# A change to a kernel

A Trainium2 kernel in Tile. Each change is traced through the code before it is run; then its result is given, and at the end why.

## The inputs

From the reference program:

~~~python
D_MODEL = 1024
BATCH = 1
SEQ = 256
DEPTH = 2
D_MIX = D_MODEL
D_RG = D_MIX // 2
RG_BLOCKS = 8
RG_BLOCK_W = D_RG // RG_BLOCKS
CONV_W = 4
RG_C = 8.0
GLA_HEADS = 4
GLA_VD = D_MIX - D_RG
GLA_KD = GLA_VD // 2
GLA_DK = GLA_KD // GLA_HEADS
GLA_DV = GLA_VD // GLA_HEADS
GLA_RANK = 16
GLA_TAU = 16.0
GLA_CHUNK = 64
D_IN = 2 * D_RG + 2 * GLA_KD + 2 * GLA_VD + GLA_RANK
D_FF = 2816
N_EXPERTS = 8
TOP_K = 2
N_DENSE = (DEPTH + 1) // 2
N_MOE = DEPTH // 2
EPS = 1e-6
DEPTH_2 = 1
GRID_W = 64
CTX_LEN = 256
HEAD_DIM = 64
A_HEADS = 4
R_HEADS = 4
R_DK = 64
R_DV = 128
A_QK = A_HEADS * 2 * HEAD_DIM
A_V = A_HEADS * 2 * HEAD_DIM
R_QK = R_HEADS * R_DK
R_V = R_HEADS * R_DV
D_IN_2 = 2 * A_QK + A_V + 2 * R_QK + 2 * R_V
D_MIX_2 = A_V + R_V
Q_BLOCK = 128
RET_CHUNK = 128
ROPE_BASE = 10000.0
N_EXPERTS_2 = 64
N_GROUPS = 8
TOPK_GROUPS = 4
TOP_K_2 = 8
D_EXPERT = D_MODEL // 4
D_SHARED = D_MODEL // 4
ROUTED_SCALE = 2.5
MOE_BLOCK = 128
NORM_EPS = 1e-6
_drawn_inputs = setup_inputs
def setup_inputs(seed=0):
    out = dict(first_inputs(seed))
    for name, value in second_inputs(seed + 1).items():
        if name != "x":
            out[name + "_2"] = value
    return out
def setup_inputs(seed=0):
    import zlib
    import numpy as np
    out = dict(_drawn_inputs(seed))
    spreads = {}
    factors = {'rg_ba': 31.975,
     'rg_bx': 6.36,
     'lambda_q2_2': 3.128,
     'lambda_k2_2': 8.0,
     'dattn_norm_g_2': 3.303,
     'ret_norm_g_2': 3.69}
    for name, (base, spread) in spreads.items():
        noise = np.random.default_rng([zlib.crc32(name.encode()), seed]).standard_normal(out[name].shape)
        drawn = base * np.exp(spread * noise) if base else spread * noise
        out[name] = __import__('jax').numpy.asarray(drawn.astype(out[name].dtype))
    for name, factor in factors.items():
        out[name] = (out[name] * factor).astype(out[name].dtype)
    return out
~~~

## The kernel

This version passes the check below. Parts that the changes do not touch are left out, as marked.

~~~python
import numpy as np
from contextlib import ExitStack
import concourse.bass as bass
import concourse.tile as tile
from concourse import mybir
F32 = mybir.dt.float32
F32R = mybir.dt.float32r
I32 = mybir.dt.int32
U32 = mybir.dt.uint32
AF = mybir.ActivationFunctionType
OP = mybir.AluOpType
AX = mybir.AxisListType
PSUM = bass.MemoryType.PSUM
EPS = 1e-6
BIG = 1.0e6
NBIG = 1.0e30
N1 = 8
N2 = 64
NU = 11
NSTAT = 2
# ... lines 21 to 28 stand in the diff
EARLY = (2, 2, 2)
PAR = {}
def _cols():
    o = 0
    for name, n in (("c", 8), ("c2", 8), ("cc", 8), ("g1", 8), ("g2", 8), ("mix0", 8), ("ffn0", 8),
                    ("mix1", 8), ("ffn1", 8), ("cw0", 16), ("cw1", 16), ("cb0", 4), ("cb1", 4),
                    ("rb0", 8), ("rb1", 8), ("lam", 8), ("ret", 4), ("retb", 8), ("bg0", 2), ("bg1", 2),
                    ("gn0", 1), ("gn1", 1), ("dg", 1), ("rg", 1), ("rbias", 64)):
# ... lines 37 to 41 left out
def _ccols():
    o = 0
    for name, n in (("id", 128), ("tri", 128), ("ones", 128), ("iota", 128), ("causal", 64), ("lt8", 64),
                    ("sel", 384), ("pm", 4), ("cap", 64)):
# ... lines 46 to 71 left out
def _consts2():
# ... lines 73 to 76 left out
    parts = [np.maximum(rel, 0.0), np.maximum(-rel, 0.0), (rel >= 0) * 0.125, (rel <= 0) * 0.125, qi]
    return np.concatenate(parts, 1).astype(np.float32)
def _rope():
# ... lines 80 to 87 left out
    cc = np.stack([c, c], 2).reshape(256, 64)
    ss = np.stack([-s, s], 2).reshape(256, 64)
# ... lines 90 to 105 left out
def layout(I):
    I = {k: np.asarray(v) for k, v in I.items()}
    A = {}
    A["x"] = I["x"].reshape(256, 1024)
    A["xc"] = I["ctx_2"].reshape(256, 1024)
    def ada(w):
        return w.reshape(8, 128, 3, 2048).transpose(2, 0, 1, 3).reshape(24, 128, 2048)
# ... lines 113 to 185 left out
class Ring:
    def __init__(self, k):
        self.k, self.order, self.at = k, [], 0
        self.ready, self.raw, self.gran, self.half, self.hold = [], [], [], None, False
        self.busy = 0
    def add(self, srcs, split=True):
        self.order += [(s, split) for s in srcs]
    def load(self):
        src, split = self.order[self.at]
# ... lines 195 to 200 left out
    def ahead(self, n):
        while len(self.ready) + len(self.raw) + (self.half is not None) < n and self.at < len(self.order):
            self.load()
    def pull(self, eng=None):
# ... lines 205 to 210 left out
        w, split = self.ready.pop(0)
# ... lines 212 to 220 left out
        for _, split in self.ready + self.order[self.at:self.at + 4]:
# ... lines 222 to 225 left out
    def early(self, n, raws, eng=None, hold=None):
        hold = self.hold if hold is None else hold
# ... lines 228 to 251 left out
class K:
    def __init__(self, ctx, tc, I, out, dbg=None, stop=None):
        self.ctx, self.tc, self.nc, self.I, self.out = ctx, tc, tc.nc, I, out
        self.dbg, self.stop = dbg or {}, stop
        nc = tc.nc
        self.V, self.S, self.G, self.T = nc.vector, nc.scalar, nc.gpsimd, nc.tensor
        ctx.enter_context(tc.manual_schedule())
        self.sb = ctx.enter_context(tc.tile_pool(name="sb", bufs=1))
        self.fillers = []
        self.prep = []
    def pool(self, name, space=None):
        kw = dict(space=space) if space is not None else {}
        return self.tc.tile_pool(name=name, bufs=1, reuse_waits="tile", **kw)
# ... lines 265 to 267 left out
    def c(self, name):
        lo, hi = CST[name]
        return self.cst[:, lo:hi]
# ... lines 271 to 273 left out
    def split(self, w, eng=None):
# ... lines 275 to 277 left out
        (eng or self.V).tensor_tensor(out=lo, in0=w, in1=hi.bitcast(F32), op=OP.subtract)
# ... lines 279 to 286 left out
    def fill(self, n=1):
        other = 1 if n < 99 else 99
        while self.fillers and (n > 0 and self.ring.can_get() if self.fillers[0][0] else other > 0):
            weights, f = self.fillers.pop(0)
            f()
            n -= weights
            other -= not weights
    def setup(self, pp):
        nc, sb, V, S = self.nc, self.sb, self.V, self.S
        I = self.I
# ... lines 297 to 317 left out
        self.ones = self.c("ones")
# ... lines 319 to 323 left out
        V.tensor_scalar(out=nv, in0=v, scalar1=-1.0, scalar2=None, op0=OP.mult)
        V.tensor_tensor(out=al, in0=v, in1=nv, op=OP.max)
        S.activation(out=e, in_=al, func=AF.Exp, scale=-1.0)
        V.tensor_scalar(out=a, in0=e, scalar1=2.0, scalar2=None, op0=OP.add)
        V.reciprocal(out=s, in_=a)
        V.tensor_tensor(out=s, in0=s, in1=e, op=OP.mult)
        V.tensor_tensor(out=s2, in0=s, in1=s, op=OP.mult)
        V.tensor_scalar(out=a, in0=s2, scalar1=1.0 / 17, scalar2=1.0 / 15, op0=OP.mult, op1=OP.add)
# ... lines 332 to 334 left out
        V.tensor_tensor(out=a, in0=a, in1=s, op=OP.mult)
        V.tensor_scalar(out=m, in0=nv, scalar1=0.0, scalar2=None, op0=OP.max)
        self.sp = sb.tile([128, n], F32, name="sp")
        V.scalar_tensor_tensor(out=self.sp, in0=a, scalar=2.0, in1=m, op0=OP.mult, op1=OP.add)
        self.sp2 = sb.tile([128, 8], F32, name="sp2")
        V.tensor_scalar(out=self.sp2, in0=self.sp[:, :8], scalar1=2.0, scalar2=None, op0=OP.mult)
        self.nsp4 = sb.tile([128, 8], F32, name="nsp4")
        V.tensor_scalar(out=self.nsp4, in0=self.sp[:, :8], scalar1=-4.0, scalar2=None, op0=OP.mult)
        self.lg = sb.tile([128, 12], F32, name="lg")
        V.tensor_scalar(out=self.lg, in0=self.sp[:, 8:20], scalar1=-1.0, scalar2=None, op0=OP.mult)
        self.rbh = sb.tile([128, 16], F32, name="rbh")
        lo = PAR["rb0"][0]
        V.tensor_scalar(out=self.rbh, in0=self.par[:, lo:lo + 16], scalar1=0.5, scalar2=None, op0=OP.mult)
        self.gnh = sb.tile([128, 4], F32, name="gnh")
        lo = PAR["gn0"][0]
        V.tensor_scalar(out=self.gnh[:, 0:2], in0=self.par[:, lo:lo + 2], scalar1=0.5, scalar2=None, op0=OP.mult)
        V.tensor_scalar(out=self.gnh[:, 2:3], in0=self.p("dg"), scalar1=0.8, scalar2=None, op0=OP.mult)
        V.tensor_scalar(out=self.gnh[:, 3:4], in0=self.p("rg"), scalar1=0.5, scalar2=None, op0=OP.mult)
        pr = pp.tile([128, 2, 64], F32, name="lpr")
        V.tensor_tensor(out=pr, in0=lq[:, 0:2], in1=lq[:, 2:4], op=OP.mult)
        l2 = pp.tile([128, 2], F32, name="l2")
        V.reduce_sum(out=l2, in_=pr, axis=AX.X)
        S.activation(out=l2, in_=l2, func=AF.Exp)
        self.nlam = sb.tile([128, 1], F32, name="nlam")
        V.tensor_tensor(out=self.nlam, in0=l2[:, 1:2], in1=l2[:, 0:1], op=OP.subtract)
        lam_init = 0.8 - 0.6 * float(np.exp(-0.3 * 0))
        V.tensor_scalar(out=self.nlam, in0=self.nlam, scalar1=-lam_init, scalar2=None, op0=OP.add)
    def ada_start(self, l):
        sb = self.sb
# ... lines 364 to 369 left out
        T = self.T
# ... lines 371 to 384 left out
    def ada_cols(self, st, b, al):
        T, V, sb = self.T, self.V, self.sb
# ... lines 387 to 394 left out
        if b == 0:
# ... lines 396 to 399 left out
            if st["modc"] is not None:
                st["Ac"] = sb.tile([128, 8], F32, name="Ac")
                V.scalar_tensor_tensor(out=st["Ac"], in0=st["modc"][:, 8:16], scalar=1.0, in1=self.p(nm), op0=OP.add, op1=OP.mult)
# ... lines 403 to 416 left out
    def ada_jobs(self, st, bs, ps, tag=("a", 1), tag2=("t", 1)):
        def al(shape, tag=tag):
            return ps.tile(shape, F32, name="ada", tag=tag[0], bufs=tag[1])
        def al2(shape):
            return al(shape, tag2)
        jobs, rest = [], []
# ... lines 423 to 435 left out
    def msq(self):
        return self.sb.tile([128, 8], F32, name="msq", tag="msq", bufs=4)
    def norm(self, x, xn, ss=None, junk=None):
        V, S = self.V, self.S
        v = self.msq()
        if ss is None:
            ss = self.msq()
            sq = xn if junk is None else junk
            S.activation(out=sq[:, 0], in_=x[:, 0], func=AF.Square, scale=1.0 / 32, accum_out=ss[:, 0:1])
            V.scalar_tensor_tensor(out=sq[:, 1], in0=x[:, 1], scalar=1.0 / 1024, in1=x[:, 1], op0=OP.mult, op1=OP.mult, accum_out=ss[:, 1:2])
            V.tensor_scalar(out=v[:, 0:2], in0=ss[:, 0:2], scalar1=EPS, scalar2=None, op0=OP.add)
        else:
            V.scalar_tensor_tensor(out=v[:, 0:2], in0=ss[:, 0:4:2], scalar=EPS, in1=ss[:, 1:4:2], op0=OP.add, op1=OP.add)
        r = self.rms(v[:, 0:2], 2)
        self.ring.early(1, 0)
        self.scaled(x, xn, r)
    def scaled(self, x, xn, r):
        V, S = self.V, self.S
        S.activation(out=xn[:, 0, 0:512], in_=x[:, 0, 0:512], func=AF.Copy, scale=r[:, 0:1])
        V.tensor_scalar(out=xn[:, 1], in0=x[:, 1], scalar1=r[:, 1:2], scalar2=None, op0=OP.mult)
        S.activation(out=xn[:, 0, 512:1024], in_=x[:, 0, 512:1024], func=AF.Copy, scale=r[:, 0:1])
    def act_tiles(self):
        hi = self.sb.tile([128, 8, 256], F32R, name="acth", tag="acth", bufs=2)
        lo = self.sb.tile([128, 8, 256], F32R, name="actl", tag="actl", bufs=2)
        return hi, lo
    def put(self, ps, A, B, hi, lo, on_act):
        V, S = self.V, self.S
# ... lines 463 to 471 left out
    def flip_xn(self, xn, ps, tags, dp):
        tag, bufs = tags[dp]
        b = ps.tile([128, 2, 256], F32, name="tps", tag=tag, bufs=bufs)
        for t in range(2):
            for k in range(2):
                d = 2 * dp + k
                self.T.transpose(b[:, k, 128 * t:128 * t + 128], xn[:, t, 128 * d:128 * d + 128], self.ident)
        return b
    def to_T(self, xn, A, B, ps, tags, banks=None):
        hi, lo = self.act_tiles()
        V, S = self.V, self.S
# ... lines 483 to 494 left out
        def parts(dp):
            c = slice(2 * dp, 2 * dp + 2)
            S.copy(hi[:, c], tt[dp])
            V.tensor_tensor(out=lo[:, c], in0=tt[dp], in1=hi[:, c].bitcast(F32), op=OP.subtract)
# ... lines 499 to 509 left out
    def proj_T(self, h, ps, w2s=None, after=()):
# ... lines 511 to 524 left out
        for half in range(2):
# ... lines 526 to 532 left out
    def proj_tok256(self, h, ps, w2s, after=()):
# ... lines 534 to 546 left out
    def w_out(self, cat, y, gate, half, ss=None, after=()):
        for cc in range(2):
# ... lines 549 to 572 left out
    def add_gated(self, y, gate, t, cc, ss=None):
        V = self.V
        s = self.sb.tile([128, 512], F32, name="gty", tag="gty", bufs=1)
        V.tensor_tensor(out=s, in0=y, in1=gate[:, 512 * cc:512 * cc + 512], op=OP.mult)
        xs = self.x[:, t, 512 * cc:512 * cc + 512]
        V.tensor_tensor(out=xs, in0=xs, in1=s, op=OP.add)
        if ss is not None:
            self.S.activation(out=y, in_=xs, func=AF.Square, scale=1.0 / 32, accum_out=ss[:, 2 * t + cc:2 * t + cc + 1])
    def mixer(self, l, st, h, jobs):
        nc, V, S, T, sb, I = self.nc, self.V, self.S, self.T, self.sb, self.I
        flat = "p a b -> p (a b)"
        with self.pool("mx") as mp, self.pool("mxp", PSUM) as ps:
# ... lines 585 to 603 left out
            fl = mp.tile([128, 128], F32R, name="fl")
# ... lines 605 to 622 left out
            for ct in range(4):
                S.activation(out=u[:, ct], in_=up[:, ct, 0:256], func=AF.Identity,
                             scale=cw[:, ct:ct + 1], bias=cb[:, ct:ct + 1])
# ... lines 626 to 686 left out
            for kk in range(2):
                for ct in range(4):
                    S.activation(out=th[kk][:, ct], in_=gb[2 * kk + ct // 2][:, ct % 2], func=AF.Tanh, scale=0.5,
                                 bias=self.rbh[:, 8 * l + 4 * kk + ct:8 * l + 4 * kk + ct + 1])
# ... lines 691 to 706 left out
            for ct in range(4):
                S.activation(out=a[:, ct], in_=th[0][:, ct], func=AF.Exp, scale=self.nsp4[:, 4 * l + ct:4 * l + ct + 1],
                             bias=self.nsp4[:, 4 * l + ct:4 * l + ct + 1])
            for ct in range(4):
                S.activation(out=th[0][:, ct], in_=th[0][:, ct], func=AF.Tanh, scale=self.sp2[:, 4 * l + ct:4 * l + ct + 1],
                             bias=self.sp2[:, 4 * l + ct:4 * l + ct + 1])
# ... lines 713 to 783 left out
            half = [[a[:, 4 * i:4 * i + 4] for a in cat] for i in range(2)]
            self.w_out(half[0], y, st["gm"], 0)
            self.heads_T(ps, sg, self.gnh[:, l:l + 1], half[1], "t", 1)
            ss = self.msq()
# ... lines 788 to 792 left out
        return ss
    def head_norm(self, sq, po, sg, mult=True):
        V = self.V
        ss = self.sb.tile([128, 8], F32, name="hss", tag="hss", bufs=1)
        V.reduce_sum(out=ss, in_=sq.rearrange("p t (a b) -> p (t a) b", a=4), axis=AX.X)
        v = self.msq()
        V.tensor_scalar(out=v, in0=ss, scalar1=1.0 / 128, scalar2=EPS, op0=OP.mult, op1=OP.add)
# ... lines 800 to 803 left out
        for t in range(2):
            src = sg[:, t] if mult else po[t]
            V.tensor_tensor(out=sg[:, t].rearrange("p (a b) -> p a b", a=4), in0=src.rearrange("p (a b) -> p a b", a=4),
                            in1=r[:, 4 * t:4 * t + 4].unsqueeze(2).broadcast_to([128, 4, 128]), op=OP.mult)
    def heads_T(self, ps, src, gain, cat, tag, bufs):
        V, S, T = self.V, self.S, self.T
        for j in range(2):
            b = ps.tile([128, 2, 256], F32, name="hT", tag=tag, bufs=bufs)
            for i in range(2):
                for t in range(2):
                    c = 2 * j + i
                    T.transpose(b[:, i, 128 * t:128 * t + 128], src[:, t, 128 * c:128 * c + 128], self.ident)
            hi, lo = cat[0][:, 2 * j:2 * j + 2], cat[1][:, 2 * j:2 * j + 2]
            S.activation(out=hi, in_=b, func=AF.Copy, scale=gain)
# ... lines 818 to 824 stand in the diff
        def second(u, G):
            b = ps.tile([128, 2, 2, 128], F32, name="gT", tag="t", bufs=tbufs)
            for f in range(2):
                for t in range(2):
                    T.transpose(b[:, f, t], G[t][:, 128 * f:128 * f + 128], self.ident)
            gh = pool.tile([128, 2, 256], F32R, name="gh", tag="gh", bufs=min(2, nu))
            gl = pool.tile([128, 2, 256], F32R, name="glo", tag="glo", bufs=min(2, nu))
            bf = b.rearrange("p f t k -> p f (t k)")
            S.copy(gh, bf)
            V.tensor_tensor(out=gl, in0=bf, in1=gh.bitcast(F32), op=OP.subtract)
            def mul(t, cc, f, w2):
                self.mm3(y[t][cc], (gh[:, f, 128 * t:128 * t + 128], gl[:, f, 128 * t:128 * t + 128]),
                         (w2[0][:, 512 * cc:512 * cc + 512], w2[1][:, 512 * cc:512 * cc + 512]),
                         u == 0 and f == 0, u == nu - 1 and f == 1)
# ... lines 839 to 844 left out
            return mul if u == nu - 1 else go
        for u in range(nu):
            hb = [ps.tile([128, 512], F32, name="fh", tag="h", bufs=2) for _ in range(2)]
            go = None
            for half in range(2):
                for g in range(2):
                    w2 = self.granule()
                    for k in range(2):
                        d = 4 * half + 2 * g + k
# ... lines 854 to 863 stand in the diff
                S.activation(out=s, in_=hb[t][:, 0:256], func=AF.Silu)
                gt = pool.tile([128, 256], F32, name="G", tag="G", bufs=2 * min(2, nu))
                V.tensor_tensor(out=gt, in0=s, in1=hb[t][:, 256:512], op=OP.mult)
                G.append(gt)
            if go is not None:
                go()
            pend = (u, G)
            self.fill(nfill)
        yield
        mul = second(*pend)
        self.ring.hold = True
        ws = self.ring.granules(2)
        for t in range(2):
            for cc in range(2):
# ... lines 878 to 880 left out
                finish(t, cc, y[t][cc])
        self.ring.hold = False
    def gather_jobs(self, mp, ps, blocks, moe):
        V, S, T = self.V, self.S, self.T
        xnh, xnl, A, B, pos, gate = [moe[k] for k in ("xnh", "xnl", "A", "B", "pos", "gate")]
        nb = len(blocks)
        light = [len(blk) > 1 for blk in blocks]
        R = {}
# ... lines 889 to 894 left out
                        V.tensor_scalar(out=P[:, t, o:o + n], in0=self.c("iota")[:, :n], scalar1=pos[:, t, col:col + 1],
                                        scalar2=None, op0=OP.is_equal)
# ... lines 897 to 899 left out
        def turned():
# ... lines 901 to 908 left out
            gp = ps.tile([128, 2], F32, name="gp", tag="t", bufs=2)
# ... lines 910 to 919 left out
        def place():
            def tile(shape, dt, tag):
                return self.sb.tile(shape, dt, name="xe", tag=tag, bufs=2)
            c = [slice(128 * j, 128 * j + 128) for j in range(nb)]
            if all(light):
                a = tile([128, 8, 256], F32, "acth")
                R["x"], R["at"] = [a[:, :, c[j]] for j in range(nb)], [(a, None, slice(0, 128 * nb), slice(0, 128 * nb))]
            elif not any(light):
                hi, lo = self.act_tiles()
                R["x"], R["at"] = [(hi[:, :, c[j]], lo[:, :, c[j]]) for j in range(nb)], [(hi, lo, slice(0, 128 * nb), slice(0, 128 * nb))]
            else:
                a, w = tile([128, 8, 128], F32, "actl"), tile([128, 2, 8, 128], F32R, "acth")
                R["x"] = [a if light[j] else (w[:, 0], w[:, 1]) for j in range(nb)]
                R["at"] = [(a, None, slice(0, 128), c[j]) if light[j] else (w[:, 0], w[:, 1], slice(0, 128), c[j]) for j in range(nb)]
        def part(d):
# ... lines 935 to 937 left out
            for t in range(2):
                for xx in (xnh, xnl):
                    T.matmul(b, xx[:, t, 128 * d:128 * d + 128], R["P"][:, t, :n], start=i == 0, stop=i == 3,
                             skip_group_check=True)
                    i += 1
            last = R.pop("last", None)
            for hi, lo, to, c in R["at"]:
                if lo is not None:
                    R["last"] = self.put(b[:, c], A[:, d:d + 1], B[:, d:d + 1], hi[:, d, to], lo[:, d, to], True)
                elif nb == len(R["at"]) or d % 2 == 0:
                    V.tensor_scalar(out=hi[:, d, to], in0=b[:, c], scalar1=A[:, d:d + 1], scalar2=B[:, d:d + 1], op0=OP.mult, op1=OP.add)
                else:
                    S.activation(out=hi[:, d, to], in_=b[:, c], func=AF.Identity, bias=B[:, d:d + 1], scale=A[:, d:d + 1])
            if last is not None:
                last()
# ... lines 953 to 959 stand in the diff
        pend = None
        def slot():
            if urgent:
                urgent.pop(0)()
            elif prep:
                prep.pop(0)()
        def second(st):
            G, u, y = st["G"], st["u"], st["y"]
            def flip():
# ... lines 969 to 971 left out
                if st["light"]:
                    st["g"] = mp.tile([128, 2, 128], F32, name="ghf", tag="gh", bufs=2)
                    S.copy(st["g"], b)
                else:
                    gh = mp.tile([128, 2, 128], F32R, name="gh", tag="gh", bufs=2)
                    gl = mp.tile([128, 2, 128], F32R, name="glo", tag="glo", bufs=2)
                    S.copy(gh, b)
                    V.tensor_tensor(out=gl, in0=b, in1=gh.bitcast(F32), op=OP.subtract)
# ... lines 980 to 999 left out
        def scatter(st, last=False):
            y, PT, j = st["y"], st["R"]["PT"], st["j"]
# ... lines 1002 to 1004 left out
            for cc in range(2):
                c = slice(512 * cc, 512 * cc + 512)
                yg.append(self.sb.tile([128, 2, 256], F32, name="yg", tag="putt", bufs=3).rearrange("p a b -> p (a b)"))
                V.tensor_tensor(out=yg[cc], in0=y[cc], in1=moe["gf"][:, c], op=OP.mult)
                S.copy(yh[:, c], yg[cc])
            for cc in range(2):
                c = slice(512 * cc, 512 * cc + 512)
                V.tensor_tensor(out=yl[:, c], in0=yg[cc], in1=yh[:, c].bitcast(F32), op=OP.subtract)
            def job(cc, t):
                c = slice(512 * cc, 512 * cc + 512)
# ... lines 1015 to 1018 left out
                if last:
                    tail(t, cc, b)
            return [lambda cc=cc, t=t: job(cc, t) for cc in range(2) for t in range(2)]
        for gi, blocks in enumerate(groups):
            nxt = None
            while prep:
# ... lines 1025 to 1030 stand in the diff
                light = len(blk) > 1
                x = R["x"][j]
                y = [ps.tile([128, 512], F32, name="ey", tag="y", bufs=4) for _ in range(2)]
                for u in range(nu):
                    hb = ps.tile([128, 512], F32, name="eh", tag="h", bufs=2)
                    go = None
# ... lines 1037 to 1039 left out
                    for half in range(2):
                        if light:
                            w = [self.ring.get(), self.ring.get()]
                        for k in range(4):
                            d = 4 * half + k
# ... lines 1045 to 1054 left out
                            if nu == 1 and go is not None and light and not pend["light"] and d in HALF2:
# ... lines 1056 to 1060 left out
                    if nu == 1 and go is not None and not pend["light"]:
# ... lines 1062 to 1065 left out
                    V.scalar_tensor_tensor(out=G, in0=hb[:, 256:512], scalar=R["gs"][:, j:j + 1], in1=si, op0=OP.mult, op1=OP.mult)
                    if go is not None:
                        go()
                        if nu == 1:
                            self.ring.early(2, 0)
                        if pend["u"] == nu - 1:
                            urgent += scatter(pend)
                    pend = dict(G=G, u=u, y=y, light=light, R=R, j=j)
            R = nxt
        while urgent:
            urgent.pop(0)()
        flip, go = second(pend)
        flip()
        while prep:
            prep.pop(0)()
        go()
        for f in scatter(pend, True):
            f()
    def dense_fallback(self, n, src, gtab, moe, ps):
        tc, nc, V, S, T = self.tc, self.nc, self.V, self.S, self.T
        xnh, xnl, A, B, gf = [moe[k] for k in ("xnh", "xnl", "A", "B", "gf")]
        mm = T.matmul
        with self.pool("fb") as fp:
            h = self.sb.tile([128, 8, 256], F32, name="hfb", tag="acth", bufs=2)
            for dp in range(4):
                b = ps.tile([128, 2, 256], F32, name="fbt", tag="t", bufs=2)
                for k in range(2):
                    d = 2 * dp + k
                    for t in range(2):
                        o = b[:, k, 128 * t:128 * t + 128]
                        mm(o, xnh[:, t, 128 * d:128 * d + 128].bitcast(F32), self.ident, start=True, stop=False, skip_group_check=True)
                        mm(o, xnl[:, t, 128 * d:128 * d + 128].bitcast(F32), self.ident, start=False, stop=True, skip_group_check=True)
                    S.activation(out=h[:, d], in_=b[:, k], func=AF.Identity, bias=B[:, d:d + 1], scale=A[:, d:d + 1])
            ga = fp.tile([128, 2, 1], F32, name="ga")
            sh = fp.tile([128, 2, n], F32, name="gsh")
            w = fp.tile([128, 2048], F32, name="wfb")
            si = fp.tile([128, 256], F32, name="sfb")
            G = fp.tile([128, 2, 256], F32, name="Gfb")
            gT = fp.tile([128, 2, 128], F32, name="gTfb")
            with tc.For_i(0, n) as i:
                def load(k):
                    nc.sync.dma_start(w, src[bass.ds(i, 1), k].rearrange("o p n -> p (o n)"))
                V.tensor_copy(ga, gtab[:, :, 0:1])
                V.tensor_copy(sh[:, :, :n - 1], gtab[:, :, 1:])
                V.tensor_copy(gtab[:, :, :n - 1], sh[:, :, :n - 1])
                hb = [ps.tile([128, 512], F32, name="fbh", tag="h", bufs=2) for _ in range(2)]
                for half in range(2):
                    load(half)
                    for t in range(2):
                        for k in range(4):
                            d = 4 * half + k
# ... lines 1117 to 1131 left out
    def xn_parts(self, xn, xnh, xnl, t):
        self.S.copy(xnh[:, t], xn[:, t])
        self.V.tensor_tensor(out=xnl[:, t], in0=xn[:, t], in1=xnh[:, t].bitcast(F32), op=OP.subtract)
# ... lines 1135 to 1138 left out
        S, V, w = self.S, self.V, self.rw
# ... lines 1140 to 1142 left out
        V.tensor_tensor(out=wl, in0=w, in1=wh.bitcast(F32), op=OP.subtract)
        return wh, wl
    def router(self, rp, ps, wh, wl, n, h):
        S, V, T = self.S, self.V, self.T
        b = ps.tile([128, 512], F32, name="lgT", tag="t", bufs=2)
        for d in range(8):
            for i, (a, k) in enumerate(((wh, 0), (wh, 1), (wl, 0))):
# ... lines 1150 to 1152 left out
        S.copy(lT, b[:n, :256])
# ... lines 1154 to 1157 left out
    def rank8(self, rp, v):
        V = self.V
        s = [128, 2, 8, 8]
        o, e = v.unsqueeze(2).broadcast_to(s), v.unsqueeze(3).broadcast_to(s)
        gt = rp.tile(s, F32, name="rgt", tag="rgt", bufs=1)
        eq = rp.tile(s, F32, name="req", tag="req", bufs=1)
        V.tensor_tensor(out=gt, in0=o, in1=e, op=OP.is_gt)
        V.tensor_tensor(out=eq, in0=o, in1=e, op=OP.is_equal)
        lt = self.c("lt8").rearrange("p (a b) -> p a b", a=8)
        for t in range(2):
            V.tensor_tensor(out=eq[:, t], in0=eq[:, t], in1=lt, op=OP.mult)
        V.tensor_tensor(out=gt, in0=gt, in1=eq, op=OP.add)
        r = rp.tile([128, 2, 8], F32, name="rank8", tag="rank8", bufs=1)
        V.reduce_sum(out=r, in_=gt, axis=AX.X)
        return r
# ... lines 1173 to 1179 stand in the diff
            xnl = mp.tile([128, 2, 1024], F32R, name="xnl")
            gate = mp.tile([128, 2, 8], F32, name="gate")
            ov = mp.tile([128, 2, 8], F32, name="ov")
            pos = mp.tile([128, 2, 8], F32, name="pos")
# ... lines 1184 to 1201 stand in the diff
                b = ps.tile([128, 2, 8], F32, name="posp", tag="t", bufs=2)
                tri, ones = self.c("tri"), self.ones
# ... lines 1204 to 1209 stand in the diff
                    S.activation(out=gate[:, t], in_=lg[:, t], func=AF.Exp, bias=nm[:, t:t + 1])
                V.tensor_tensor(out=gate, in0=gate, in1=sel, op=OP.mult)
                s = rp.tile([128, 2], F32, name="gsum")
# ... lines 1213 to 1269 stand in the diff
        mm = T.matmul
        with self.pool("m2") as mp, self.pool("m2p", PSUM) as ps:
            self.fillers += jobs(ps)
            def bank(shape, tag):
                return ps.tile(shape, F32, name="ps_" + tag, tag=tag, bufs=dict(h=2, t=1, s=2, y=2, a=1)[tag])
# ... lines 1275 to 1278 left out
            def proj(hh, w2s, f1=None, f2=None):
                b = bank([128, 2, 256], "h")
                def then(f):
# ... lines 1282 to 1285 left out
                    self.fill(1)
# ... lines 1287 to 1289 left out
            self.ring.hold = True
# ... lines 1291 to 1300 left out
            xn = mp.tile([128, 2, 1024], F32, name="xn2", tag="rv")
# ... lines 1302 to 1341 left out
            ex = mp.tile([128, 8, 128], F32, name="ex", tag="pp")
# ... lines 1343 to 1362 left out
            units = [(hd, t) for hd in range(4) for t in range(2)]
# ... lines 1364 to 1477 left out
            def gate(j):
# ... lines 1479 to 1513 left out
            ss = self.msq()
# ... lines 1515 to 1517 left out
    def moe2(self, st, ss):
        nc, tc, V, S, T, I, sb = self.nc, self.tc, self.V, self.S, self.T, self.I, self.sb
        A, B, gf = st["A2"], st["B2"], st["gf"]
        with self.pool("me") as mp, self.pool("mep", PSUM) as ps, self.pool("eg") as gp:
            xnh = mp.tile([128, 2, 1024], F32R, name="xnh")
            xnl = mp.tile([128, 2, 1024], F32R, name="xnl")
            gate = mp.tile([128, 2, 64], F32, name="gate")
            pos = mp.tile([128, 2, 64], F32, name="pos")
            perm = mp.tile([64, 64], F32, name="perm")
            order = mp.tile([1, 64], I32, name="order")
            flag = mp.tile([1, 1], I32, name="flag")
            ident = self.ident
            with self.pool("sh") as sp, self.pool("rt") as rp:
                xn = self.sb.tile([128, 2, 1024], F32, name="xn", tag="acth", bufs=2)
# ... lines 1532 to 1542 left out
                sel = rp.tile(s3, F32, name="sel")
# ... lines 1544 to 1551 left out
                gm = rp.tile([128, 2, 8], F32, name="gm_")
# ... lines 1553 to 1581 left out
                V.reduce_sum(out=s, in_=sc, axis=AX.X)
# ... lines 1583 to 1587 left out
                dg = rp.tile([64, 64], F32, name="dgk")
# ... lines 1589 to 1591 left out
                key = rp.tile([64, 1], F32, name="key")
                def slots():
                    b = ps.tile([128, 512], F32, name="cntp", tag="t", bufs=2)
                    for t in range(2):
                        T.matmul(b[:64, 0:1], mk[:, t], self.ones[:, 0:1], start=t == 0, stop=t == 1, skip_group_check=True)
                    V.tensor_copy(cnt, b[:64, 0:1])
                    V.scalar_tensor_tensor(out=key, in0=cnt, scalar=64.0, in1=pm[:, 3:4], op0=OP.mult, op1=OP.add)
                    V.scalar_tensor_tensor(out=key, in0=pm[:, 2:3], scalar=BIG, in1=key, op0=OP.mult, op1=OP.add)
                    V.tensor_scalar(out=dg, in0=ident[:64, :64], scalar1=key, scalar2=None, op0=OP.mult)
                    b = ps.tile([128, 512], F32, name="posT", tag="t", bufs=2)
# ... lines 1602 to 1616 stand in the diff
                S.copy(gT, b[:64, 0:256])
                b = ps.tile([128, 512], F32, name="ordp", tag="t", bufs=2)
                T.matmul(b[0:1, 0:64], pm[:, 0:1], perm, start=True, stop=True, skip_group_check=True)
                T.matmul(b[0:1, 64:128], cnt, perm, start=True, stop=True, skip_group_check=True)
                V.tensor_copy(order, b[0:1, 0:64])
                fl = rp.tile([1, 64], F32, name="fl")
                V.tensor_tensor(out=fl, in0=b[0:1, 64:128], in1=self.c("cap")[0:1], op=OP.is_gt)
                self.xn_parts(xn, xnh, xnl, 1)
# ... lines 1625 to 1627 left out
                for i, a in enumerate((posT, gT)):
                    for t in range(2):
                        T.matmul(b[:, i, t], a[:, 128 * t:128 * t + 128], perm, start=True, stop=True, skip_group_check=True)
                V.tensor_scalar(out=pos, in0=b[:, 1], scalar1=0.0, scalar2=BIG, op0=OP.is_equal, op1=OP.mult)
                V.tensor_tensor(out=pos, in0=pos, in1=b[:, 0], op=OP.add)
                V.tensor_copy(gate, b[:, 1])
                groups = self.groups2()
                moe = dict(xnh=xnh, xnl=xnl, A=A, B=B, pos=pos, gate=gate, gf=gf)
                jobs, R = self.gather_jobs(gp, ps, groups[0], moe)
                jobs.pop(0)()
                f1 = rp.tile([1, 1], F32, name="f1")
                V.reduce_sum(out=f1, in_=fl, axis=AX.X)
                V.tensor_copy(flag, f1)
# ... lines 1641 to 1649 left out
            fl = nc.values_load(flag[0:1, 0:1], min_val=0, max_val=64)
            with tc.If(fl > 0):
                with self.pool("fg") as fp:
                    gtab = fp.tile([128, 2, N2], F32, name="gtab")
# ... lines 1654 to 1667 left out
            with self.pool("ex") as ep:
                fg = self.sb.tile([128, 1024], F32, name="fg", tag="gm", bufs=1)
                nc.gpsimd.dma_start(fg, I["fg"][1])
                sx = self.msq()
                def tail(t, cc, b):
                    xs, i = self.x[:, t, 512 * cc:512 * cc + 512], 2 * t + cc
                    S.activation(out=b, in_=xs, func=AF.Square, scale=1.0 / 32, accum_out=sx[:, i:i + 1])
                    V.tensor_tensor(out=xs, in0=xs, in1=fg[:, 512 * cc:512 * cc + 512], op=OP.mult)
# ... lines 1676 to 1695 left out
    def units(self, src, n, between=None):
        for u in range(n + 1):
            if u < n:
                self.ring.add(src(u)[0:2])
            if u > 0:
                self.ring.add(src(u - 1)[2:3])
            if between is not None and u < n:
                between(u)
    def moe2_tiles(self, fixed):
        I, nc = self.I, self.nc
        regs = {}
        def tile_of(k, i):
            def f():
                if k < NSTAT:
                    return I["we"][k, i]
                if k not in regs:
                    regs[k] = nc.sync.value_load(self.order[0:1, k:k + 1], min_val=0, max_val=N2 - 1)
                return I["we"][bass.ds(regs[k], 1), i].rearrange("o p n -> p (o n)")
# ... lines 1714 to 1726 left out
    def run(self):
        I = self.I
        self.ring = ring = Ring(self)
        with self.pool("sp") as pp:
            self.setup(pp)
        wd, wada, wm = I["wd"], I["wada"], I["wm"]
        def dense(o, n):
            ring.add([wd[o + i] for i in range(n)])
        def ada(l, b):
            return [wada[24 * l + 8 * b + d] for d in range(8)]
# ... lines 1737 to 1741 left out
        ring.add(ada(0, 0), split=False)
        extra = ada(0, 1) + ada(0, 2)
# ... lines 1744 to 1746 left out
        with self.pool("a0", PSUM) as ps, self.pool("n0") as np_:
            xn = np_.tile([128, 2, 1024], F32, name="xn")
            self.norm(self.x, xn)
            jobs = self.ada_jobs(st0, (0,), ps, ("a", 1), ("a", 1))
# ... lines 1751 to 1755 left out
            h = self.to_T(xn, st0["A1"], st0["B1"], ps, None, banks)
        ss = self.mixer(0, st0, h, lambda ps: self.ada_jobs(st0, (1, 2), ps))
# ... lines 1758 to 1761 left out
        extra = ada(1, 0)
        self.units(lambda u: [wd[FFN + 3 * u + i] for i in range(3)], NU,
                   lambda u: (ring.add(extra[:1], split=False), extra[:1] and extra.pop(0)))
        extra = ada(1, 1) + ada(1, 2)
        mixed(WIN[1], extra, PER)
        mixed(WOUT[1], extra, PERO)
        with self.pool("f0") as fp, self.pool("f0p", PSUM) as ps:
            with self.pool("n1") as np_:
                xn = np_.tile([128, 2, 1024], F32, name="xn")
                self.norm(self.x, xn, ss)
                h = self.to_T(xn, st0["A2"], st0["B2"], ps, [("y", 4)] * 4)
            self.fillers += self.ada_jobs(st1, (0,), ps)
            gf = st0["gf"]
            ss = self.msq()
            for _ in self.ffn(h, NU, ps, lambda t, cc, y: self.add_gated(y, gf, t, cc, ss), fp, 1, 1):
                pass
            self.dump("xf0", self.x)
            with self.pool("n2") as np_:
# ... lines 1780 to 1787 stand in the diff
            return
        extra = ada(2, 1) + ada(2, 2)
        mixed(WIN2, extra, (2, 2, 2, 2, 1, 1, 1, 1, 1, 1, 1, 1))
        dense(WOUT2, 4)
        st2 = self.ada_start(2)
        with self.pool("hc") as hp:
            hcf = hp.tile([128, 8, 256], F32, name="hcf")
            hc, sx, su = self.moe1(st1, st2, ss, hcf)
        self.units(lambda u: [wd[SHARED + i] for i in range(3)], 1)
        self.moe2_tiles(True)
        ss = self.mixer2(st2, lambda ps: self.ada_jobs(st2, (1, 2), ps), hc, sx, su)
        if self.stop == "xm2":
            return
        self.moe2(st2, ss)
    def dump_h(self, name, h):
        if name in self.dbg:
            t = self.sb.tile([128, 2048], F32, name="dmp", tag="ring", bufs=RING)
# ... lines 1805 to 1810 left out
    arrays, I = {}, {}
# ... lines 1812 to 1814 left out
        I[name] = nc.dram_tensor(f"in_{name}_dram", a.shape, mybir.dt.from_np(a.dtype), kind="ExternalInput").ap()
# ... lines 1816 to 1821 left out
~~~

## The check

Each version is built for the chip and then run in the instruction-level simulator with its race detector on. The run must end, and the outputs must be finite and agree with the reference within bounds. A version can fail by a data race, a semaphore race, a deadlock, NaN or inf, wrong values, a read of memory that it has not written, or a refusal by the build. The simulator fills memory that was never written with NaN and refuses most reads of bytes that still belong to an earlier tile. Tile gives a tile its slot at its first write; tiles of one tag take their slots in the order in which the code first writes them, while other ready work may be reordered; a deadlock over slots is found when the kernel is built. The race detector takes semaphore waits and drains, with what follows from them, as order. Queue order serves between TensorE's matmuls and transposes, except in the row-tile case below; on another engine it does not order a compute instruction's write after an earlier compute instruction's read, whatever the distance. It also counts as data races, when nothing orders them, two engines on one PSUM bank and 32-partition quadrant, reads included; two matmuls from different row tiles of one tiling mode into one bank and quadrant; and two Pool instructions in which different Q7 cores both read or both write the same 16 partitions, the cores being counted from each operand's start partition. A wait on an engine's compute instruction covers its earlier compute instructions. Most reads of SBUF or PSUM bytes last written under another tensor's name are refused, padding included.

## Change 1, to the kernel above

~~~diff
--- before.py
+++ after.py
@@ -21,8 +21,9 @@
 NHEAVY = 8
 RING = 7
 NSPLIT = 4
-MID = 2
+MID = (5, 6)
 EARLY2 = (3, 5)
+FILL1 = (3, 3)
 HALF2 = (5, 6)
 AHEAD = 5
 PER, PERO = (1, 1, 1, 2, 2, 2, 2, 2, 2, 1), (0, 0, 0, 0)
@@ -818,7 +819,7 @@
             f = "p a b -> p (a b)"
             V.scalar_tensor_tensor(out=lo.rearrange(f), in0=b.rearrange(f), scalar=gain,
                                    in1=hi.bitcast(F32).rearrange(f), op0=OP.mult, op1=OP.subtract)
-    def ffn(self, h, nu, ps, finish, pool, nfill, tbufs, mid=()):
+    def ffn(self, h, nu, ps, finish, pool, nfill, tbufs, mid={}):
         V, S, T = self.V, self.S, self.T
         y = [[ps.tile([128, 512], F32, name="fy", tag="y", bufs=4) for _ in range(2)] for _ in range(2)]
         pend = None
@@ -854,10 +855,10 @@
                         for t in range(2):
                             self.mm3(hb[t], (h[0][:, d, 128 * t:128 * t + 128], h[1][:, d, 128 * t:128 * t + 128]),
                                      (w2[0][:, 512 * k:512 * k + 512], w2[1][:, 512 * k:512 * k + 512]), d == 0, d == 7)
+                        if d in mid:
+                            mid[d]()
                     if half == 0 and g == 1 and pend is not None:
                         go = second(*pend)
-                    for f in mid[2 * half + g:2 * half + g + 1]:
-                        f()
             G = []
             for t in range(2):
                 s = pool.tile([128, 256], F32, name="si", tag="si", bufs=2)
@@ -953,7 +954,7 @@
             if d == 7 and "last" in R:
                 R.pop("last")()
         return [first] + [lambda d=d: part(d) for d in range(8)] + [turned], R
-    def experts(self, groups, nu, moe, gp, mp, ps, R, extra, tail):
+    def experts(self, groups, nu, moe, gp, mp, ps, R, extra, tail, lead=()):
         V, S, T = self.V, self.S, self.T
         mm = T.matmul
         urgent, prep = [], []
@@ -1025,6 +1026,8 @@
                 prep.pop(0)()
             if gi + 1 < len(groups):
                 prep, nxt = self.gather_jobs(gp, ps, groups[gi + 1], moe)
+                if gi == 0:
+                    prep = list(lead) + prep
             else:
                 prep = extra
             for j, blk in enumerate(blocks):
@@ -1173,7 +1176,7 @@
     def moe1(self, st, st2, ss, hcf):
         nc, tc, V, S, T, I = self.nc, self.tc, self.V, self.S, self.T, self.I
         A, B = st["A2"], st["B2"]
-        with self.pool("me") as mp, self.pool("mep", PSUM) as ps:
+        with self.pool("me") as mp, self.pool("mep", PSUM) as ps, self.pool("eg") as gp:
             self.ring.hold = True
             self.fillers += self.ada_jobs(st2, (0,), ps, ("y", 4), ("y", 4))
             xnh = mp.tile([128, 2, 1024], F32R, name="xnh")
@@ -1184,18 +1187,17 @@
             flag = mp.tile([1, 1], I32, name="flag")
             with self.pool("rt") as rp:
                 xn = rp.tile([128, 2, 1024], F32, name="xn")
+                self.norm(self.x, xn, ss)
                 wh, wl = self.router_parts(rp, 8)
-                self.norm(self.x, xn, ss)
-                self.fill(3)
+                self.fill(FILL1[0])
                 h = self.to_T(xn, A, B, ps, [("y", 4)] * 4)
-                xc = rp.tile([128, 2, 1024], F32, name="xc")
+                xc = self.sb.tile([128, 2, 1024], F32, name="xc", tag="acth", bufs=2)
                 nc.gpsimd.dma_start(xc, I["xc"].rearrange("(t p) d -> p t d", p=128))
                 lgp = self.router(rp, ps, wh, wl, 8, h)
-                for t in range(2):
-                    self.xn_parts(xn, xnh, xnl, t)
+                self.xn_parts(xn, xnh, xnl, 0)
                 lg = rp.tile([128, 2, 8], F32, name="lg")
                 S.copy(lg, lgp)
-                self.fill(3)
+                self.fill(FILL1[1])
                 rank = self.rank8(rp, lg)
                 sel = rp.tile([128, 2, 8], F32, name="sel")
                 V.tensor_scalar(out=sel, in0=rank, scalar1=2.0, scalar2=None, op0=OP.is_lt)
@@ -1204,6 +1206,18 @@
                 T.matmul(b[:, 0], tri, sel[:, 0], start=True, stop=True, skip_group_check=True)
                 T.matmul(b[:, 1], ones, sel[:, 0], start=True, stop=False, skip_group_check=True)
                 T.matmul(b[:, 1], tri, sel[:, 1], start=False, stop=True, skip_group_check=True)
+                out_ = rp.tile([128, 2, 8], F32, name="unsel")
+                V.tensor_scalar(out=out_, in0=sel, scalar1=-BIG, scalar2=BIG, op0=OP.mult, op1=OP.add)
+                V.tensor_tensor(out=pos, in0=b, in1=out_, op=OP.add)
+                groups = [[((2 * g, 128),), ((2 * g + 1, 128),)] for g in range(N1 // 2)]
+                moe = dict(xnh=xnh, xnl=xnl, A=A, B=B, pos=pos, gate=gate, gf=st["gf"])
+                jobs, R = self.gather_jobs(gp, ps, groups[0], moe)
+                jobs.pop(0)()
+                self.xn_parts(xn, xnh, xnl, 1)
+                V.tensor_scalar(out=ov, in0=b, scalar1=128.0, scalar2=None, op0=OP.is_ge)
+                V.tensor_tensor(out=ov, in0=ov, in1=sel, op=OP.mult)
+                on = rp.tile([128, 1], F32, name="on")
+                V.reduce_sum(out=on, in_=ov.rearrange("p a b -> p (a b)"), axis=AX.X)
                 nm = rp.tile([128, 2], F32, name="nm")
                 V.tensor_reduce(out=nm, in_=lg, axis=AX.X, op=OP.max, negate=True)
                 for t in range(2):
@@ -1213,57 +1227,49 @@
                 V.reduce_sum(out=s, in_=gate, axis=AX.X)
                 V.reciprocal(out=s, in_=s)
                 V.tensor_tensor(out=gate, in0=gate, in1=s.unsqueeze(2).broadcast_to([128, 2, 8]), op=OP.mult)
-                V.tensor_scalar(out=sel, in0=sel, scalar1=-BIG, scalar2=BIG, op0=OP.mult, op1=OP.add)
-                V.tensor_tensor(out=pos, in0=b, in1=sel, op=OP.add)
-                V.tensor_scalar(out=ov, in0=b, scalar1=128.0, scalar2=None, op0=OP.is_ge)
-                V.tensor_scalar(out=sel, in0=sel, scalar1=0.0, scalar2=None, op0=OP.is_equal)
-                V.tensor_tensor(out=ov, in0=ov, in1=sel, op=OP.mult)
-                on = rp.tile([128, 1], F32, name="on")
-                V.reduce_sum(out=on, in_=ov.rearrange("p a b -> p (a b)"), axis=AX.X)
+                for i, f in enumerate(jobs):
+                    f()
+                    if i == 2:
+                        fb = ps.tile([128, 512], F32, name="flp", tag="t", bufs=2)
+                        T.matmul(fb[0:1, 0:1], on, ones[:, 0:1], start=True, stop=True)
+                        V.tensor_copy(flag, fb[0:1, 0:1])
+                    self.fill(1)
                 self.fill(99)
-                fb = ps.tile([128, 512], F32, name="flp", tag="t", bufs=2)
-                T.matmul(fb[0:1, 0:1], on, ones[:, 0:1], start=True, stop=True)
-                V.tensor_copy(flag, fb[0:1, 0:1])
                 self.norm(xc, xc, junk=hcf.rearrange("p (t d) n -> p t (d n)", t=2))
-                for dp in range(4):
-                    b = self.flip_xn(xc, ps, [("y", 4)] * 4, dp)
-                    for k in range(2):
-                        d = 2 * dp + k
-                        S.activation(out=hcf[:, d], in_=b[:, k], func=AF.Identity, bias=st2["Bc"][:, d:d + 1], scale=st2["Ac"][:, d:d + 1])
-            groups = [[((2 * g, 128),), ((2 * g + 1, 128),)] for g in range(N1 // 2)]
-            moe = dict(xnh=xnh, xnl=xnl, A=A, B=B, pos=pos, gate=gate, gf=st["gf"])
-            with self.pool("eg") as gp:
-                jobs, R = self.gather_jobs(gp, ps, groups[0], moe)
-                for f in jobs:
-                    f()
-                self.ring.hold = False
-                self.ring.ahead(RING)
-                fl = nc.values_load(flag[0:1, 0:1], min_val=0, max_val=2048)
-                with tc.If(fl > 0):
-                    with self.pool("fg") as fp:
-                        gtab = fp.tile([128, 2, N1 * NU], F32, name="gtab")
-                        V.tensor_tensor(out=ov, in0=ov, in1=gate, op=OP.mult)
-                        for t in range(2):
-                            V.tensor_copy(gtab[:, t].rearrange("p (a b) -> p a b", b=NU),
-                                          ov[:, t].unsqueeze(2).broadcast_to([128, N1, NU]))
-                        self.dense_fallback(N1 * NU, I["wm"], gtab, moe, ps)
-                with self.pool("ex") as ep:
-                    fg = self.sb.tile([128, 1024], F32, name="fg", tag="gm", bufs=1)
-                    nc.gpsimd.dma_start(fg, I["fg"][0])
-                    out = {}
-                    def parts(k):
-                        if k == 0:
-                            out["hc"] = self.act_tiles()
-                        c = slice(4 * k, 4 * k + 4)
-                        S.copy(out["hc"][0][:, c], hcf[:, c])
-                        V.tensor_tensor(out=out["hc"][1][:, c], in0=hcf[:, c], in1=out["hc"][0][:, c].bitcast(F32), op=OP.subtract)
-                    sx, su = self.msq(), self.msq()
-                    def tail(t, cc, b):
-                        xs, i = self.x[:, t, 512 * cc:512 * cc + 512], 2 * t + cc
-                        S.activation(out=b, in_=xs, func=AF.Square, scale=1.0 / 32, accum_out=sx[:, i:i + 1])
-                        V.tensor_tensor(out=xs, in0=xs, in1=fg[:, 512 * cc:512 * cc + 512], op=OP.mult)
-                        S.activation(out=b, in_=xs, func=AF.Square, scale=1.0 / 32, accum_out=su[:, i:i + 1])
-                    self.experts(groups, NU, moe, gp, ep, ps, R, [lambda k=k: parts(k) for k in range(2)], tail)
+            def context(dp):
+                b = self.flip_xn(xc, ps, [("t", 2)] * 4, dp)
+                for k in range(2):
+                    d = 2 * dp + k
+                    S.activation(out=hcf[:, d], in_=b[:, k], func=AF.Identity, bias=st2["Bc"][:, d:d + 1], scale=st2["Ac"][:, d:d + 1])
+            lead = [lambda dp=dp: context(dp) for dp in range(4)]
+            self.ring.hold = False
+            self.ring.ahead(RING)
+            fl = nc.values_load(flag[0:1, 0:1], min_val=0, max_val=2048)
+            with tc.If(fl > 0):
+                with self.pool("fg") as fp:
+                    gtab = fp.tile([128, 2, N1 * NU], F32, name="gtab")
+                    V.tensor_tensor(out=ov, in0=ov, in1=gate, op=OP.mult)
+                    for t in range(2):
+                        V.tensor_copy(gtab[:, t].rearrange("p (a b) -> p a b", b=NU),
+                                      ov[:, t].unsqueeze(2).broadcast_to([128, N1, NU]))
+                    self.dense_fallback(N1 * NU, I["wm"], gtab, moe, ps)
+            with self.pool("ex") as ep:
+                fg = self.sb.tile([128, 1024], F32, name="fg", tag="gm", bufs=1)
+                nc.gpsimd.dma_start(fg, I["fg"][0])
+                out = {}
+                def parts(k):
+                    if k == 0:
+                        out["hc"] = self.act_tiles()
+                    c = slice(4 * k, 4 * k + 4)
+                    S.copy(out["hc"][0][:, c], hcf[:, c])
+                    V.tensor_tensor(out=out["hc"][1][:, c], in0=hcf[:, c], in1=out["hc"][0][:, c].bitcast(F32), op=OP.subtract)
+                sx, su = self.msq(), self.msq()
+                def tail(t, cc, b):
+                    xs, i = self.x[:, t, 512 * cc:512 * cc + 512], 2 * t + cc
+                    S.activation(out=b, in_=xs, func=AF.Square, scale=1.0 / 32, accum_out=sx[:, i:i + 1])
+                    V.tensor_tensor(out=xs, in0=xs, in1=fg[:, 512 * cc:512 * cc + 512], op=OP.mult)
+                    S.activation(out=b, in_=xs, func=AF.Square, scale=1.0 / 32, accum_out=su[:, i:i + 1])
+                self.experts(groups, NU, moe, gp, ep, ps, R, [lambda k=k: parts(k) for k in range(2)], tail, lead)
         return out["hc"], sx, su
     def mixer2(self, st, jobs, hc, sx, su):
         nc, V, S, T, sb, I = self.nc, self.V, self.S, self.T, self.sb, self.I
@@ -1602,15 +1608,16 @@
                     T.matmul(b[:64, 0:256], mk[:, 0], tri2, start=True, stop=False, skip_group_check=True)
                     T.matmul(b[:64, 128:256], mk[:, 1], tri2[:, 0:128], start=False, stop=True, skip_group_check=True)
                     S.copy(posT, b[:64, 0:256])
+                def ranks():
+                    b = ps.tile([128, 512], F32, name="keyr", tag="t", bufs=2)
+                    T.matmul(b[:64, 0:64], self.ones[:64, :64], dg, start=True, stop=True)
+                    V.tensor_scalar(out=dg, in0=b[:64, 0:64], scalar1=key, scalar2=None, op0=OP.is_gt)
+                    rk = rp.tile([64, 1], F32, name="rk")
+                    V.reduce_sum(out=rk, in_=dg, axis=AX.X)
+                    V.tensor_scalar(out=perm, in0=self.c("iota")[:64, :64], scalar1=rk, scalar2=None, op0=OP.is_equal)
+                sh = self.ffn(h, 1, ps, lambda t, cc, y: self.add_gated(y, gf, t, cc), sp, 0, 2, {MID[0]: slots, MID[1]: ranks})
+                next(sh)
                 self.xn_parts(xn, xnh, xnl, 0)
-                sh = self.ffn(h, 1, ps, lambda t, cc, y: self.add_gated(y, gf, t, cc), sp, 0, 2, MID * [lambda: None] + [slots])
-                next(sh)
-                b = ps.tile([128, 512], F32, name="keyr", tag="t", bufs=2)
-                T.matmul(b[:64, 0:64], self.ones[:64, :64], dg, start=True, stop=True)
-                V.tensor_scalar(out=dg, in0=b[:64, 0:64], scalar1=key, scalar2=None, op0=OP.is_gt)
-                rk = rp.tile([64, 1], F32, name="rk")
-                V.reduce_sum(out=rk, in_=dg, axis=AX.X)
-                V.tensor_scalar(out=perm, in0=self.c("iota")[:64, :64], scalar1=rk, scalar2=None, op0=OP.is_equal)
                 b = ps.tile([128, 512], F32, name="gtp", tag="t", bufs=2)
                 for t in range(2):
                     T.transpose(b[:64, 128 * t:128 * t + 128], sc[:, t], ident)
@@ -1780,8 +1787,8 @@
                 xn = np_.tile([128, 2, 1024], F32, name="xn")
                 self.norm(self.x, xn, ss)
                 h = self.to_T(xn, st1["A1"], st1["B1"], ps, [("y", 4)] * 4)
-        self.units(lambda u: [wm[u, i] for i in range(3)], N1 * NU,
-                   lambda u: ring.add(ada(2, 0), split=False) if u == 0 else None)
+        ring.add(ada(2, 0), split=False)
+        self.units(lambda u: [wm[u, i] for i in range(3)], N1 * NU)
         ss = self.mixer(1, st1, h, lambda ps: self.ada_jobs(st1, (1, 2), ps))
         self.dump("xm1", self.x)
         if self.stop == "xm1":
~~~

### Trace

1. Diff hunk by hunk.
- Constants: `MID` becomes `(5, 6)`, and `FILL1 = (3, 3)` is new.
- `ffn`: `mid` is now a dict keyed by `d` and is called inside the `k` loop. It touches PSUM tags "h", "y" and "t".
- `experts`: `lead=()` is put in front of the prep list of the first group.
- `moe1` pools: "eg" opens beside "me" and "mep", so it now coexists with "rt".
- `moe1` head: `norm` comes before `router_parts`. `xc` moves from pool "rt" to `self.sb`, tag "acth", bufs=2. Only `xn_parts(.., 0)` stays before the rank work.
- `moe1` middle: `out_` is a new tile, `pos` is computed earlier, and group 0 is gathered inside "rt". The flag matmul sits after job i == 2.
- `moe1` tail: the turning of `xc` into `hcf` becomes four `context(dp)` closures passed as `lead`. PSUM tag goes from "y" to "t".
- `moe2`: `ranks` becomes a mid job at d == 6 and `slots` runs at d == 5. `xn_parts(.., 0)` follows `next(sh)`.
- `run`: the ada(2, 0) ring entries go before the expert units.

2. `ffn` mid dict. For nu=1 the loop visits half 0 with d = 0..3 and half 1 with d = 4..7. `d in mid` fires `slots` after d=5 and `ranks` after d=6. `slots` writes `key` and `dg`, and `ranks` reads `dg`, then `key`, then overwrites `dg` from PSUM. `perm` is written by `ranks` and first read in the "ordp" matmuls, which come after `next(sh)`. The first layer's call passes no `mid`, and the default `{}` is never mutated. `ranks` uses `T.matmul` into its own "t" bank, so the open groups in the "h" banks are not cleared. Closed.

3. Values of `pos` and `ov`. `out_ = sel * -BIG + BIG` gives 0 where selected and 1e6 elsewhere, and `pos = b + out_` equals the old sum. `ov = (b >= 128) * sel`, with `sel` still 0/1, equals the former `(sel == 0)` of the transformed mask. `gate` multiplies by `sel`, still 0/1. `out_`, `on` and `fb` are each written before they are read. Closed.

4. Group 0 inside "rt". `jobs.pop(0)()` runs `first`, whose printed lines build P from `pos`, already written. The `xnh`/`xnl` halves for t=1 are written by `xn_parts(.., 1)` before any `part(d)` reads them. `gate` is finished before the remaining jobs run, so `turned` can read it. The body of `first` is partly left out. "eg" outlives "rt" and was opened before it, so closing order is nested. The SBUF total cannot be formed from the printed lines; "rt" itself loses 2·1024·4 = 8192 bytes per partition for `xc`.

5. Flag. `fb` takes a "t" bank and `V.tensor_copy(flag, fb[0:1, 0:1])` empties it. `values_load(flag...)` comes afterwards. Its matmul operand `on` is written earlier by `reduce_sum`. Closed by those lines.

6. `xc` under "acth". How many tiles of that tag are live at once? The tag has 2 slots of 8·256·4 = 8192 bytes. The first writes in code order in `moe1`, up to group 1's, are:
- `h` hi from `to_T` (`act_tiles`), read by `router`;
- `xc`, by `nc.gpsimd.dma_start(xc, ...)`;
- group 0's hi, by `part(0)`. Each block is `((2 * g, 128),)`, so `len(blk) > 1` is False, `light` is `[False, False]`, and `place` takes `hi, lo = self.act_tiles()`;
- `h` "hfb" in `dense_fallback`: `self.sb.tile([128, 8, 256], F32, name="hfb", tag="acth", bufs=2)`;
- group 1's hi in `experts`.

7. Slots by hand. Call them X and Y. `h` sits in X and `xc` in Y. Group 0's hi needs a slot: `h` is last read by the router matmuls, already issued, so X becomes free and group 0's hi goes there. Does the missing body of `place`'s caller matter? `R["x"]` must be written before `experts` reads `x = R["x"][j]`, and the loop `for i, f in enumerate(jobs): f()` issues all eight parts before the `If`. So group 0's hi is in X before the fallback.

8. The fallback. `S.activation(out=h[:, d], in_=b[:, k], ...)` is the first write of "hfb", inside `tc.If(fl > 0)`. It is traced and built whatever the flag holds at run time. Slot X holds group 0's hi, whose last reads are the expert matmuls of group 0, after the `If`. Slot Y holds `xc`, whose last reads are `self.flip_xn(xc, ps, ...)` in `context(3)`. Is any `context` issued before the `If`? `lead` is only a list of lambdas. It is passed to `self.experts(..., tail, lead)` and popped by `slot()` from `prep` or by `while prep` at the next group. All of that follows the `If`.

9. Can a reordering save it? An `If` is scheduled as a discrete unit, so an instruction outside cannot be interleaved into it. The kernel also runs under `tc.manual_schedule()`. The transposes of `xc` write `ps` tag "t" banks in `experts`, after the `If` block. Hence the "hfb" write waits for a release of X or Y, and both releases depend on instructions behind the `If`. That is a cycle over slots: three live tiles (`xc`, group 0 hi, "hfb") in two slots.

10. The version before, counted the same way: `h` in X, `xc` in "rt", group 0's hi in Y, "hfb" in X after the router. There were two live tiles at most. The moved `xc` is what makes the third. In `moe2` the acth tiles are `xn`, `h`, group hi and "hfb". `xn` is last read in `xn_parts(.., 1)` and `h` in the shared `ffn`, whose closing lines are partly left out; this diff does not add a tile there.

11. Remaining places. In `experts`, `context` comes before group 1's parts in `prep`, so group 1's hi would follow the last read of `xc`; that order is sound. `hcf` serves as junk in `norm` and is then rewritten by `context`, and `parts(k)` reads it only in the last group through `extra`. `context` asks for "t" with 2 banks and its ACTIVATEs empty each one. The ring order change matches the ada tiles being consumed in `moe1` fills before the experts' units; `Ring` bodies are left out.

12. Weighing. The arithmetic, the mid jobs and the flag close. The slot cycle in "acth" does not depend on data or on timing, because the fallback is always built. The build should find that the first write of "hfb" can never get a slot, before any simulation starts. The space total of "eg" with "rt" stays an unseen but lesser risk. The forecast is a deadlock over slots.

Verdict before the run: it deadlocks (chance of passing: 4 in 100).

### Result

The version deadlocked.

~~~text
DeadlockException: Deadlock detected!
Tile hfb_4273 (needed by I-4262, BassTileConditionalBlock from kernel.py::1248) is waiting for a slot of tag 'acth' of pool 'sb' (bufs=2); all of that tag's slots are held by acth_4088, xc_4011.
If the tiles on a line above must be live at the same time, raise bufs= for their tag or give some of them another tag.
  line 1824, in kernel: with tile.TileContext(nc) as tc:
~~~

## Trying a fix

Steps 6 to 9 already found it: hfb_4273 in the conditional block needs "acth" of pool 'sb' (bufs=2), held by group 0's acth_4088 and xc_4011, both read after the `If`. A repair must supply a third place. "actl" has one: there only group 0's lo outlives the router.

~~~diff
--- before.py
+++ after.py
@@ -1090,5 +1090,5 @@
         mm = T.matmul
         with self.pool("fb") as fp:
-            h = self.sb.tile([128, 8, 256], F32, name="hfb", tag="acth", bufs=2)
+            h = self.sb.tile([128, 8, 256], F32, name="hfb", tag="actl", bufs=2)
             for dp in range(4):
                 b = ps.tile([128, 2, 256], F32, name="fbt", tag="t", bufs=2)
~~~

In `moe1`, "actl" holds group 0's lo and h's lo, last read by the router, so "hfb" gets the latter's slot. Both tags hold 8192 bytes per slot, so no space is added. In `moe2` the slot depends on h's lo being dead before the `If`, likely as h's hi had to be. `context` frees `xc` before group 1's hi. Left-out users of "actl" and a hidden later fault remain the risk, which is moderate. Chance of passing: 82 in 100.

The patched version passed the check.

The run confirms that the build finds a slot for `hfb` under "actl" in both callers of `dense_fallback`, and that the whole version passes, though it was not run on a chip. The patch cures the fault and keeps all of the change. A third place was not the only possible repair, as the try had it: running the `context` closures before the `If` would release the slot of `xc` in time, but would take back that part of the change. For `moe2` the forecast guessed at left-out lines, and called it likely. No other hunk was tested alone.

## Why change 1 failed

The deciding rule is in the notes on Tile and in the message: a tag has `bufs` slots, and a tile keeps its slot until its last use. The instructions of an `If` are scheduled as one unit, so a tile first written inside it cannot wait for a release that lies behind it. The block is always built, whatever the flag holds. Before the change `xc` lay in "rt" and was turned before the `If`, which left "acth" a slot for `hfb`.

On a chip. The build stops while the instructions are being ordered, so no program exists and nothing reaches a chip.

The trace in hindsight. The verdict before the run was right. Step 6 counted the tiles of "acth", and steps 7 to 9 decided the case; they hold. Steps 4, 10 and 11 rested partly on left-out lines: `first`, the end of the shared `ffn`, and the `Ring` bodies. The patched version passes with "eg" open beside "rt" and with the new ring order, so neither the space total nor that order stops this version in the check.

To carry over. When a tile moves into a shared tag, or its last read moves behind a `tc.If`, count the tiles of that tag that are live across the conditional block against `bufs`, and leave a slot for a tile first written inside it.
